# A change to a kernel

A Trainium2 kernel in Tile. Each change is traced through the code before it is run; then its result is given, and at the end why.

## The inputs

From the reference program:

~~~python
D_MODEL = 2048
BATCH = 1
SEQ = 256
DEPTH = 2
N_MEM = 256
EPS = 1e-6
SC_WIDTH = 1024
SC_KERNEL = 3
SSD_HEADS = 32
SSD_HEAD_DIM = 64
SSD_WIDTH = SSD_HEADS * SSD_HEAD_DIM
SSD_STATE = 128
SSD_GROUPS = 4
SSD_CONV = 4
SSD_CHUNK = 128
SSD_CONV_DIM = SSD_WIDTH + 2 * SSD_GROUPS * SSD_STATE
DT_MIN = 0.001
DT_MAX = 0.1
MLA_HEADS = 16
MLA_Q_RANK = 768
MLA_KV_RANK = 512
MLA_NOPE = 128
MLA_ROPE = 64
MLA_V = 128
MLA_WIDTH = MLA_HEADS * MLA_V
ROPE_THETA = 10000.0
Q_BLOCK = 128
MEM_HEADS = 4
MEM_HEAD_DIM = 128
MEM_WIDTH = MEM_HEADS * MEM_HEAD_DIM
EVEN_SPLITS = (SC_WIDTH, SC_WIDTH, SC_WIDTH, SC_WIDTH,
               SSD_WIDTH, SSD_CONV_DIM, SSD_HEADS, MEM_WIDTH, MEM_WIDTH)
EVEN_IN = sum(EVEN_SPLITS)
EVEN_OUT = SC_WIDTH + SSD_WIDTH + MEM_WIDTH
ODD_SPLITS = (MLA_Q_RANK, MLA_KV_RANK, MLA_ROPE, MLA_WIDTH, MEM_WIDTH, MEM_WIDTH)
ODD_IN = sum(ODD_SPLITS)
ODD_OUT = MLA_WIDTH + MEM_WIDTH
kernel_name = "hybrid_shortconv_ssd_mla_memory"
~~~

## The kernel

This version passes the check below. Parts that the changes do not touch are left out, as marked.

~~~python
from contextlib import ExitStack
import numpy as np
import concourse.bass as bass
import concourse.tile as tile
from concourse import mybir
from concourse.masks import make_identity
from concourse._compat import with_exitstack
F32 = mybir.dt.float32
F32R = mybir.dt.float32r
BF16 = mybir.dt.bfloat16
I32 = mybir.dt.int32
AF = mybir.ActivationFunctionType
ALU = mybir.AluOpType
AX = mybir.AxisListType
P = 128
T = 256
D = 2048
EPS = 1e-6
NEG = -1.0e30
MAGIC = 12582912.0
SPLIT_AHEAD = 2
LOAD_AHEAD = 2
SUB = 1024
RAW = 2048
N_SLOTS = 51
_COLS = {}
_NCOL = 0
# ... lines 28 to 31 left out
_SSD_B = 16
_SSD_C = 20
# ... lines 34 to 39 left out
    for _ in range(5):
# ... lines 41 to 45 left out
class _Stream:
    def __init__(self, nc, pool, raw_bufs, w_bufs):
        self.nc, self.pool, self.raw_bufs, self.w_bufs = nc, pool, raw_bufs, w_bufs
        self.units, self.subs, self.raws = [], [], []
        self.n_load = self.n_split = 0
    def add(self, src, step, kts, mm, post, name, sub=SUB):
        n = src.shape[1]
        assert n == step * kts
        ui = len(self.units)
        first = len(self.subs)
        off = 0
        while off < n:
            ln = min(RAW, n - off)
            ri = len(self.raws)
            self.raws.append(dict(src=src[:, off:off + ln], n=ln, name=f"{name}r{off}"))
            so = 0
            while so < ln:
                sl = min(sub, ln - so)
                self.subs.append(dict(raw=ri, off=so, n=sl, k0=(off + so) // step, step=step, name=f"{name}_{off + so}"))
                so += sl
            off += ln
        self.units.append(dict(first=first, last=len(self.subs), kts=kts, mm=mm, post=post, name=name))
    def _load(self, upto):
        while self.n_load < min(upto, len(self.raws)):
            r = self.raws[self.n_load]
            t = self.pool.tile([P, RAW], F32, name=f"raw_{r['name']}", tag="raw", bufs=self.raw_bufs)
# ... lines 72 to 80 left out
    def _split(self, upto):
        while self.n_split < min(upto, len(self.subs)):
# ... lines 83 to 86 left out
            h = self.pool.tile([P, SUB], F32R, name=f"wh_{s['name']}", tag="wh", bufs=self.w_bufs)
            l = self.pool.tile([P, SUB], F32R, name=f"wl_{s['name']}", tag="wl", bufs=self.w_bufs)
# ... lines 89 to 92 left out
    def prefetch(self):
        self._load(LOAD_AHEAD)
    def run(self):
        live = []
        for u in self.units:
            acc = None
            for si in range(u["first"], u["last"]):
                s = self.subs[si]
                self._split(si + 1 + min(SPLIT_AHEAD, 2 * si))
                self._load(s["raw"] + 1 + LOAD_AHEAD)
                st = s["step"]
                for kk in range(s["n"] // st):
                    k = s["k0"] + kk
                    acc = u["mm"](acc, k, k == 0, k == u["kts"] - 1,
                                  s["h"][:, kk * st:(kk + 1) * st], s["l"][:, kk * st:(kk + 1) * st])
                live = [g for g in live if next(g, self) is not self]
            g = u["post"](acc)
            if g is not None and next(g, self) is not self:
                live.append(g)
        while live:
            live = [g for g in live if next(g, self) is not self]
@with_exitstack
def trunk_kernel(ctx, tc, a, out):
    nc = tc.nc
    V, A, G, PE = nc.vector, nc.scalar, nc.gpsimd, nc.tensor
    cst = ctx.enter_context(tc.tile_pool(name="cst", bufs=1))
    slot = ctx.enter_context(tc.tile_pool(name="slot", bufs=N_SLOTS))
    wp = ctx.enter_context(tc.tile_pool(name="wp", bufs=1))
    tp = ctx.enter_context(tc.tile_pool(name="tp", bufs=2))
    pmm = ctx.enter_context(tc.tile_pool(name="pmm", bufs=3, space=bass.MemoryType.PSUM))
    pat = ctx.enter_context(tc.tile_pool(name="pat", bufs=3, space=bass.MemoryType.PSUM))
    pyy = ctx.enter_context(tc.tile_pool(name="pyy", bufs=2, space=bass.MemoryType.PSUM))
    def S(name, dt=F32):
        return slot.tile([P, 512], dt, name=name, tag="s")
    def tmp(name, tag, bufs=2, shape=(P, T), dt=F32):
        return tp.tile(list(shape), dt, name=name, tag=tag, bufs=bufs)
    stream = _Stream(nc, wp, 3, 4)
    ups = []
    for i in range(3):
        u_ = cst.tile([P, T + 4], F32, name=f"up{i}")
        G.memset(u_[:, 0:3], 0.0)
        ups.append(u_)
    def next_up():
        ups.append(ups.pop(0))
        return ups[-1]
    warm = cst.tile([P, 1], F32, name="warm")
    V.memset(warm, 0.0)
    A.activation(warm, warm, AF.Tanh)
    cols = cst.tile([P, _NCOL], F32, name="cols")
    A.dma_start(cols, a["cols"])
    def col(name, i=0, n=P):
        return cols[:n, _COLS[name] + i:_COLS[name] + i + 1]
    c0 = _COLS["cv_w"]
    G.tensor_scalar(cols[:, c0:c0 + 120], cols[:, c0:c0 + 120], 0.5, None, ALU.mult)
    ident = cst.tile([P, P], F32, name="ident")
    make_identity(nc, ident)
    identb = cst.tile([P, P], BF16, name="identb")
    G.tensor_copy(identb, ident)
    ones = cst.tile([P, P], F32, name="ones")
    G.memset(ones, 1.0)
    dbc = cst.tile([P, 32], F32, name="dbc")
    A.dma_start(dbc, a["ssd_d"].partition_broadcast(P))
    mask_qk = cst.tile([P, P], BF16, name="mask_qk")
    G.memset(mask_qk, 0.0)
    G.affine_select(out=mask_qk, in_=mask_qk, compare_op=ALU.is_ge, fill=NEG, base=0, pattern=[[-1, P]],
                    channel_multiplier=1)
    mask_kq = cst.tile([P, 2, P], BF16, name="mask_kq")
    G.memset(mask_kq, 0.0)
    G.affine_select(out=mask_kq, in_=mask_kq, compare_op=ALU.is_ge, fill=NEG, base=0, pattern=[[0, 2], [1, P]],
                    channel_multiplier=-1)
    sel = cst.tile([64, 32], F32R, name="sel")
    G.tensor_copy(sel[0:32], ident[0:32, 0:32])
    G.tensor_copy(sel[32:64], ident[32:64, 32:64])
    perm = cst.tile([P, 4, 32], F32, name="perm")
    for i in range(4):
        G.tensor_copy(perm[:, i, :], ident[:, (i ^ 1) * 32:(i ^ 1) * 32 + 32])
    perm = perm.rearrange("p a b -> p (a b)")
    dram = ctx.enter_context(tc.tile_pool(name="dram", bufs=1, space=bass.MemoryType.DRAM))
    x1d = [dram.tile([P, 4 * T], F32, name=f"x1d{g}") for g in range(4)]
    def rsqrt(ssq, n, out):
        m = ssq.shape[1]
        v = tmp("nv", "nv", 2, (P, 4))[:, :m]
        V.tensor_scalar(v, ssq, 1.0 / n, EPS, ALU.mult, ALU.add)
        f = tmp("nf", "nf", 2, (P, 4))[:, :m]
        V.tensor_copy(f, v.bitcast(I32))
        V.tensor_scalar(f, f, -0.5, 1597463007.0, ALU.mult, ALU.add)
        yi = tmp("ni", "ni", 2, (P, 4), I32)[:, :m]
        V.tensor_copy(yi, f)
        y = yi.bitcast(F32)
        for i in range(4):
            V.tensor_tensor(f, y, y, ALU.mult)
            V.scalar_tensor_tensor(f, f, -0.5, v, ALU.mult, ALU.mult)
            nxt = out if i == 3 else tmp("ny", "ny", 3, (P, 4))[:, :m]
            V.scalar_tensor_tensor(nxt, f, 1.5, y, ALU.add, ALU.mult)
            y = nxt
    def rcol(accs, n, name):
        pc = pat.tile([P, 2], F32, name=f"{name}_pc", tag="at")
        for i in range(2):
            for k, acc in enumerate(accs):
                PE.matmul(pc[:, i:i + 1], acc[:, i * P:(i + 1) * P], ones[:, 0:1], start=k == 0, stop=k == len(accs) - 1)
        r = tmp(f"{name}_r", "rcol", 3, (P, 2))
        rsqrt(pc, n, r)
        return r
    def rbcast(r, name, tag="rb", bufs=2):
        pb = pat.tile([P, T], F32, name=f"{name}_pb", tag="at")
        for i in range(2):
            dg = tmp("dg", "dg", 2, (P, P))
            V.tensor_scalar(dg, ident, r[:, i:i + 1], None, ALU.mult)
            PE.matmul(pb[:, i * P:(i + 1) * P], ones, dg, start=True, stop=True)
        rb = tmp(name, tag, bufs)
        A.copy(rb, pb)
        return rb
    def hl(dst, src):
        A.copy(dst[:, 0:T], src)
        V.tensor_tensor(dst[:, T:2 * T], src, dst.bitcast(F32)[:, 0:T], ALU.subtract)
    def mm_st(x, m=P):
        def f(ps, k, first, last, wh, wl):
            if ps is None:
                ps = pmm.tile([P, 512], F32, name="ps_mm", tag="mm")
            PE.matmul(ps[:m], wh, x[k], start=first, stop=False)
            PE.matmul(ps[:m, 0:T], wl, x[k][:, 0:T], start=False, stop=last)
            return ps
        return f
    def mm_tm(x):
        def f(ps, k, first, last, wh, wl):
            if ps is None:
                ps = [pmm.tile([P, 512], F32, name=f"ps_tm{i}", tag="mm") for i in range(2)]
            for i in range(2):
                h, l = x[k][:, i * P:(i + 1) * P], x[k][:, T + i * P:T + (i + 1) * P]
                PE.matmul(ps[i], h, wh, start=first, stop=False)
                PE.matmul(ps[i], h, wl, start=False, stop=False)
                PE.matmul(ps[i], l, wh, start=False, stop=last)
            return ps
        return f
    def ev(ps, dst, m=P, scale=None):
        s1 = tmp("s1", "s1", 3)
        if scale is None:
            A.copy(s1[:m], ps[:m, T:2 * T])
            V.tensor_tensor(dst, ps[:m, 0:T], s1[:m], ALU.add)
        else:
            A.mul(s1[:m], ps[:m, T:2 * T], scale)
            V.scalar_tensor_tensor(dst, ps[:m, 0:T], scale, s1[:m], ALU.mult, ALU.add)
    def silu(zh, name, dst=None):
        th = tmp(f"{name}_th", "th", 2)
        A.activation(th, zh, AF.Tanh)
        zs = tmp(name, "zs", 2) if dst is None else dst
        V.scalar_tensor_tensor(zs, th, 1.0, zh, ALU.add, ALU.mult)
        return zs
    memx = []
    x0 = []
    def load_mem(at):
        if at % 1024 == 0:
            i = at // 1024
            memx.append(S(f"memx{i}"))
            nc.sync.dma_start(memx[i], a["memT"][:, 2 * i * T:(2 * i + 2) * T])
    stream.hook = load_mem
    def load_x():
        for i in range(8):
            x0.append(S(f"x0_{i}"))
            nc.sync.dma_start(x0[i], a["xT"][:, 2 * i * T:(2 * i + 2) * T])
    class _Lazy:
        def __init__(self, n, ahead, make):
            self.t, self.n, self.ahead, self.make = [], n, ahead, make
        def __getitem__(self, k):
            while len(self.t) < min(self.n, k + 1 + self.ahead):
                self.t.append(self.make(len(self.t)))
            return self.t[k]
    st = {}
    def make_mem(k):
        src = memx[k // 2][:, (k % 2) * T:(k % 2 + 1) * T]
        t = S(f"memHL{k}", F32R)
        A.activation(t[:, 0:T], src, AF.Copy, scale=col("mem_g", k))
        V.scalar_tensor_tensor(t[:, T:2 * T], src, col("mem_g", k), t.bitcast(F32)[:, 0:T], ALU.mult, ALU.subtract)
        if k % 2 == 1:
            sq = S("msq")
            G.tensor_tensor(sq, memx[k // 2], memx[k // 2], ALU.mult)
            if k == 1:
                st["macc"] = sq
            else:
                G.tensor_tensor(st["macc"], st["macc"], sq, ALU.add)
        return t
    memHL = _Lazy(16, 2, make_mem)
    hHL = []
    def x_norm():
        acc = S("xacc")
        for i in range(8):
            if i == 0:
                load_x()
                A.square(acc, x0[i])
            else:
                sq = S("sq2")
                A.square(sq, x0[i])
                G.tensor_tensor(acc, acc, sq, ALU.add)
        for _ in range(4):
            yield
        rc = rcol([acc[:, 0:T], acc[:, T:2 * T]], D, "r0")
        yield
        r0 = rbcast(rc, "r0b")
        for k in range(16):
            hn = tmp("hn", "hn", 2)
            V.scalar_tensor_tensor(hn, x0[k // 2][:, (k % 2) * T:(k % 2 + 1) * T], col("g0", k), r0, ALU.mult, ALU.mult)
            hh = S(f"h{k}", F32R)
            hl(hh, hn)
            hHL.append(hh)
    kT = {}
    vm = {}
    def rope_tables():
        rs_ = [S(f"rp{i}") for i in range(3)]
        R_ = lambda i: rs_[i // 2][:, (i % 2) * T:(i % 2 + 1) * T]
        pi_ = S("posi", I32)[:, 0:T]
        nc.sync.dma_start(pi_, a["pos"].partition_broadcast(P))
        ang = R_(0)
        V.tensor_copy(ang, pi_)
        yield
        G.tensor_scalar(ang, ang, col("inv"), None, ALU.mult)
        aH = S("angH", F32R)[:, 0:T]
        V.tensor_copy(aH, ang)
        aL = R_(1)
        aHf = aH.bitcast(F32)
        G.tensor_tensor(aL, ang, aHf, ALU.subtract)
        cs = _inv_2pi_pieces()
        f = R_(2)
        G.tensor_scalar(f, aHf, cs[4], None, ALU.mult)
        t1, t2 = R_(3), R_(4)
        for src, i, rnd in ((aL, 3, 0), (aHf, 3, 0), (aL, 2, 0), (aHf, 2, 1), (aL, 1, 1), (aHf, 1, 1), (aL, 0, 1), (aHf, 0, 1)):
            G.tensor_scalar(t1, src, cs[i], None, ALU.mult)
            if rnd:
                G.tensor_scalar(t2, t1, MAGIC, None, ALU.add)
                G.tensor_scalar(t2, t2, MAGIC, None, ALU.subtract)
                G.tensor_tensor(t1, t1, t2, ALU.subtract)
            G.tensor_tensor(f, f, t1, ALU.add)
            yield
            yield
        G.tensor_scalar(t2, f, MAGIC, None, ALU.add)
        G.tensor_scalar(t2, t2, MAGIC, None, ALU.subtract)
        G.tensor_tensor(f, f, t2, ALU.subtract)
        yield
        V.tensor_scalar(f, f, 0.4999999, -0.4999999, ALU.min, ALU.max)
        sn = cst.tile([P, T], F32, name="sinT")
        cs_ = cst.tile([P, T], F32, name="cosT")
        A.activation(sn, f, AF.Sin, scale=2 * np.pi)
        A.activation(t1, f, AF.Sin, scale=np.pi)
        G.tensor_scalar(sn, sn, col("sgn"), None, ALU.mult)
        G.tensor_tensor(t1, t1, t1, ALU.mult)
        G.tensor_scalar(cs_, t1, -2.0, 1.0, ALU.mult, ALU.add)
        st["sin"], st["cos"] = sn, cs_
    def mem_norm():
        acc = st["macc"]
        rc = rcol([acc[:, 0:T], acc[:, T:2 * T]], D, "rmc")
        st["rmc"] = rc
        yield
        st["rm"] = rbcast(rc, "rm", "rm", 1)
    def put_k(l, j, ps):
        if j % 2 == 0:
            kT[l, j // 2] = S(f"kT{l}_{j}")
        k = kT[l, j // 2][:, (j % 2) * T:(j % 2 + 1) * T]
        ev(ps, k)
        return k
    def post_k0(pss):
        ks = [put_k(0, j, ps) for j, ps in enumerate(pss)]
        yield from x_norm()
        yield
        yield from mem_norm()
        yield
        for k in ks:
            V.tensor_tensor(k, k, st["rm"], ALU.mult)
    def post_k1(j):
        def f(ps):
            k = put_k(1, j, ps)
            V.tensor_tensor(k, k, st["rm"], ALU.mult)
        return f
    def post_v(l):
        def f(ps):
            vm[l] = []
            for i in range(2):
                v = S(f"vm{l}_{i}")
                A.mul(v, ps[i], st["rmc"][:, i:i + 1])
                vm[l].append(v)
        return f
    def mm_k0(pss, k, first, last, wh, wl):
        if pss is None:
            pss = [(pmm if i < 2 else pyy).tile([P, 512], F32, name=f"ps_k0{i}", tag="mm" if i < 2 else "py") for i in range(4)]
        for i in range(4):
            PE.matmul(pss[i], wh[:, i * P:(i + 1) * P], memHL[k], start=first, stop=False)
            PE.matmul(pss[i][:, 0:T], wl[:, i * P:(i + 1) * P], memHL[k][:, 0:T], start=False, stop=last)
        return pss
    stream.add(a["wk0"][0], 512, 16, mm_k0, post_k0, "wk0", sub=512)
    stream.add(a["wv0"][0], 512, 16, mm_tm(memHL), post_v(0), "wv0")
    for j in range(4):
        stream.add(a["wk1"][j], P, 16, mm_st(memHL), post_k1(j), f"wk1_{j}")
    stream.add(a["wv1"][0], 512, 16, mm_tm(memHL), post_v(1), "wv1")
    yHL = {}
    def post_dt(ps):
        ds = [S(f"dts{i}") for i in range(3)]
        D_ = lambda i, n=T: ds[i // 2][0:32, (i % 2) * T:(i % 2) * T + n]
# ... lines 388 to 390 left out
        na = D_(1)
        V.scalar_tensor_tensor(na, v, -1.0, v, ALU.mult, ALU.min)
        u = D_(2)
        A.activation(u, na, AF.Exp)
# ... lines 395 to 404 left out
        V.scalar_tensor_tensor(q, q, 2.0, u, ALU.mult, ALU.mult)
        dt = D_(2)
        V.scalar_tensor_tensor(dt, v, 0.0, q, ALU.max, ALU.add)
        na_ = tmp("nega", "nega", 1, (32, 1))
        A.activation(na_, col("a_log", 0, 32), AF.Exp)
        dA = D_(0)
        V.tensor_scalar(dA, dt, na_, -1.0, ALU.mult, ALU.mult)
        ac = D_(3)
        for c in range(2):
            V.tensor_tensor_scan(ac[:, c * P:(c + 1) * P], ones[:32], dA[:, c * P:(c + 1) * P], 0.0, ALU.mult, ALU.add)
        e1 = D_(4, P)
        A.activation(e1, ac[:, P:T], AF.Exp)
        acHL = S("acHL", F32R)[0:64, 0:384]
        lo = S("aclo")[0:32, 0:384]
        A.copy(acHL[0:32, 0:T], ac)
        A.copy(acHL[0:32, T:384], e1)
        V.tensor_tensor(lo[:, 0:T], ac, acHL.bitcast(F32)[0:32, 0:T], ALU.subtract)
        V.tensor_tensor(lo[:, T:384], e1, acHL.bitcast(F32)[0:32, T:384], ALU.subtract)
        A.copy(acHL[32:64, :], lo)
        de = D_(1, P)
        A.activation(de, ac[:, 0:P], AF.Exp, bias=ac[:, P - 1:P], scale=-1.0)
        V.tensor_tensor(de, de, dt[:, 0:P], ALU.mult)
        yield
        yield
        yield
        yield
        yield
        yield
        pt = pat.tile([P, 160], F32, name="pt_dt", tag="at")
        for i, src in enumerate((ac[:, 0:P], ac[:, P:T], dt[:, 0:P], dt[:, P:T], de)):
            PE.transpose(pt[:, i * 32:(i + 1) * 32], src, ident[:32, :32])
        nac = cst.tile([P, 64], F32, name="nac")
        A.mul(nac, pt[:, 0:64], -1.0)
        dtt = cst.tile([P, 96], F32, name="dtt")
        A.copy(dtt, pt[:, 64:160])
        st["acHL"], st["nac"], st["dtt"] = acHL, nac, dtt
    def conv(up, j, taps, wname, dst, bias=None):
        if bias is None:
            V.tensor_scalar(dst, up[:, taps - 1:taps - 1 + T], col(wname, j * taps + taps - 1), None, ALU.mult)
        else:
            V.tensor_scalar(dst, up[:, taps - 1:taps - 1 + T], col(wname, j * taps + taps - 1), bias, ALU.mult, ALU.add)
        for t in range(taps - 2, -1, -1):
            V.scalar_tensor_tensor(dst, up[:, t:t + T], col(wname, j * taps + t), dst, ALU.mult, ALU.add)
    def conv_silu(ps, j, dst):
        up = next_up()
        ev(ps, up[:, 3:3 + T])
        c = tmp("cv", "ta", 2)
        conv(up, j, 4, "cv_w", c, col("cv_b", j))
        th = tmp("cth", "th", 2)
        A.activation(th, c, AF.Tanh)
        V.scalar_tensor_tensor(dst, th, 1.0, c, ALU.add, ALU.mult)
    Bt, Ct, cbT, Btok = {}, {}, {}, {}
    def post_B(g):
        def f(ps):
            if g % 2 == 0:
                Bt[g] = S(f"Bt{g}")
                Bt[g + 1] = Bt[g][:, T:2 * T]
                Bt[g] = Bt[g][:, 0:T]
            conv_silu(ps, _SSD_B + g, Bt[g])
            yield
            yield
            pt = pat.tile([P, P], F32, name="ptB", tag="at")
            PE.transpose(pt, Bt[g][:, 0:P], ident)
            if g == 0:
                Bk = S("Btok")
                for i in range(4):
                    Btok[i] = Bk[:, i * P:(i + 1) * P]
            A.copy(Btok[g], pt)
        return f
    def post_C(g):
        def f(ps):
            if g % 2 == 0:
                Ct[g] = S(f"Ct{g}")
                Ct[g + 1] = Ct[g][:, T:2 * T]
                Ct[g] = Ct[g][:, 0:T]
                cbT[g] = S(f"cbT{g}")
                cbT[g + 1] = cbT[g][:, T:2 * T]
                cbT[g] = cbT[g][:, 0:T]
            conv_silu(ps, _SSD_C + g, Ct[g])
            yield
            yield
            pc = pat.tile([P, T], F32, name="pcb", tag="at")
            for c in range(2):
                PE.matmul(pc[:, c * P:(c + 1) * P], Bt[g][:, c * P:(c + 1) * P], Ct[g][:, c * P:(c + 1) * P],
                          start=True, stop=True)
            A.copy(cbT[g], pc)
        return f
    def post_xs(j):
        def f(ps):
            g, jj = j // 4, j % 4
            if jj == 0:
                st["py"] = [pyy.tile([P, 512], F32, name=f"py{g}_{c}", tag="py") for c in range(2)]
                st["xsd"] = [S(f"xsd{g}_{c}") for c in range(2)]
            py, xsd = st["py"], st["xsd"]
            xs = tmp("xs", "xs", 2)
            conv_silu(ps, j, xs)
            ms, css = [], []
            dtt = st["dtt"]
            for hh in range(2):
                h = 2 * j + hh
                pb = pat.tile([P, 384], F32, name="pb", tag="at")
                PE.matmul(pb, sel[:, h:h + 1].to_broadcast([64, P]), st["acHL"], start=True, stop=False)
                PE.matmul(pb[:, 0:T], identb, mask_kq.rearrange("p a b -> p (a b)"), start=False, stop=True)
                m = tmp("m", "m", 4)
                for c in range(2):
                    A.activation(m[:, c * P:(c + 1) * P], pb[:, c * P:(c + 1) * P], AF.Exp,
                                 bias=st["nac"][:, c * 32 + h:c * 32 + h + 1])
                G.tensor_tensor(m, m, cbT[g], ALU.mult)
                cs = tmp("cs", "cs", 4, (P, P))
                V.tensor_tensor(cs, pb[:, T:384], Ct[g][:, P:T], ALU.mult)
                ms.append(m)
                css.append(cs)
            yield
            yield
            pt = pat.tile([P, 2, 2, 64], F32, name="ptx", tag="at")
            for c in range(2):
                PE.transpose(pt[:, c].rearrange("p h d -> p (h d)"), xs[:, c * P:(c + 1) * P], ident)
            xd = tmp("xd", "xd", 2, (P, 2, 2, 64))
            bc = lambda ap: ap.unsqueeze(2).to_broadcast([P, 2, 64])
            for c in range(2):
                V.tensor_tensor(xd[:, c], pt[:, c], bc(dtt[:, c * 32 + 2 * j:c * 32 + 2 * j + 2]), ALU.mult)
                V.tensor_tensor(xsd[c][:, jj * P:(jj + 1) * P].rearrange("p (h d) -> p h d", h=2), pt[:, c],
                                bc(dbc[:, 2 * j:2 * j + 2]), ALU.mult)
            xe = tmp("xe", "xe", 2, (P, 2, 64))
            V.tensor_tensor(xe, pt[:, 0], bc(dtt[:, 64 + 2 * j:64 + 2 * j + 2]), ALU.mult)
            yield
            pse = pat.tile([P, P], F32, name="pse", tag="at")
            PE.matmul(pse, Btok[g], xe.rearrange("p h d -> p (h d)"), start=True, stop=True)
            se = tmp("se", "se", 2, (P, P))
            A.copy(se, pse)
            for hh in range(2):
                o = slice(jj * P + hh * 64, jj * P + hh * 64 + 64)
                PE.matmul(py[0][:, o], ms[hh][:, 0:P], xd[:, 0, hh, :], start=True, stop=True)
                PE.matmul(py[1][:, o], ms[hh][:, P:T], xd[:, 1, hh, :], start=True, stop=False)
                PE.matmul(py[1][:, o], css[hh], se[:, hh * 64:(hh + 1) * 64], start=False, stop=True)
        return f
    def post_z(g):
        def f(ps):
            py, xsd = st["py"], st["xsd"]
            zs = []
            for c in range(2):
                th = S("zth")
                A.activation(th, ps[c], AF.Tanh, scale=0.5)
                V.scalar_tensor_tensor(th, th, 1.0, ps[c], ALU.add, ALU.mult)
                zs.append(th)
            yield
            yield
            ssq_ = tmp("gss", "gss", 2, (P, 2))
            for c in range(2):
                V.tensor_tensor(xsd[c], py[c], xsd[c], ALU.add)
                V.scalar_tensor_tensor(xsd[c], xsd[c], 0.5, zs[c], ALU.mult, ALU.mult)
                A.activation(zs[c], xsd[c], AF.Square, accum_out=ssq_[:, c:c + 1])
            rg = tmp("grg", "grg", 2, (P, 2))
            rsqrt(ssq_, 512, rg)
            for c in range(2):
                V.tensor_scalar(xsd[c], xsd[c], rg[:, c:c + 1], None, ALU.mult)
            yield
            yield
            for i in range(2):
                pt = pat.tile([P, 2, T], F32, name="ptg", tag="at")
                for e in range(2):
                    for c in range(2):
                        PE.transpose(pt[:, e, c * P:(c + 1) * P], xsd[c][:, (2 * i + e) * P:(2 * i + e + 1) * P], ident)
                for e in range(2):
                    jj = 4 * g + 2 * i + e
                    t = S(f"yb{jj}", F32R)
                    yHL[jj] = t
                    A.activation(t[:, 0:T], pt[:, e], AF.Copy, scale=col("ssd_g", jj))
                    V.scalar_tensor_tensor(t[:, T:2 * T], pt[:, e], col("ssd_g", jj), t.bitcast(F32)[:, 0:T],
                                           ALU.mult, ALU.subtract)
        return f
    def attn_mem(l, j, q, key):
        k = kT[l, j // 2][:, (j % 2) * T:(j % 2 + 1) * T]
        ps = pat.tile([P, 2, T], F32, name="ps_s", tag="at")
# ... lines 579 to 581 left out
        V.tensor_reduce(nm, ps, AX.X, ALU.max, negate=True)
# ... lines 583 to 591 left out
        pt = pat.tile([P, 2, T], F32, name="ps_pt", tag="at")
        for i in range(2):
            for b in range(2):
                PE.transpose(pt[:, b, i * P:(i + 1) * P], p[:, i, b * P:(b + 1) * P], ident)
        pT = S("pT").rearrange("p (i t) -> p i t", t=T)
        V.tensor_copy(pT, pt)
        yield
        po = pyy.tile([P, T], F32, name="po", tag="py")
# ... lines 600 to 605 left out
    MS = 128 ** -0.5
    def post_mq0(j):
        def f(ps):
            q = tmp("q", "q", 3)
            ev(ps, q, scale=MS)
            yield
            yield from attn_mem(0, j, q, 16 + j)
        return f
    def post_mz0(j):
        def f(ps):
            zh = tmp("zh", "zh", 2)
            ev(ps, zh, scale=0.5)
            st["zm", 16 + j] = silu(zh, "zs")
        return f
    def post_scv(j):
        def f(ps):
            v = tmp("scv", "xs", 2)
            ev(ps, v)
            st["scv"] = v
            if j == 0:
                yield from rope_tables()
        return f
    def post_scc(ps):
        c = tmp("scc", "ta", 2)
        ev(ps, c)
        up = next_up()
        V.tensor_tensor(up[:, 3:3 + T], c, st["scv"], ALU.mult)
        st["up"] = up[:, 1:]
    def post_scb(j):
        def f(ps):
            b = tmp("scb", "ta", 2)
            ev(ps, b)
            cv = tmp("sccv", "yd", 2)
            conv(st["up"], j, 3, "sc_w", cv)
            V.tensor_tensor(cv, cv, b, ALU.mult)
            st["scy"] = cv
        return f
    def post_scz(j):
        def f(ps):
            zh = tmp("zh", "zh", 2)
            ev(ps, zh, scale=0.5)
            zs = silu(zh, "zs")
            t = tmp("sct", "hn", 2)
            V.tensor_tensor(t, st["scy"], zs, ALU.mult)
            yHL[20 + j] = S(f"ya{j}", F32R)
            hl(yHL[20 + j], t)
        return f
    w0 = a["w_in0"]
    stream.add(a["w_dt"], 32, 16, mm_st(hHL, 32), post_dt, "dt")
    xb0 = 32
    for g in range(4):
# ... lines 657 to 673 left out
        def f(ps):
            if j % 4 == 0:
                st["xr"] = [S(f"xr{j}_{i}") for i in range(2)]
                for i in range(2):
                    nc.sync.dma_start(st["xr"][i], a["xT"][:, (j + 2 * i) * T:(j + 2 * i + 2) * T])
            x = st["xr"][(j % 4) // 2][:, (j % 2) * T:(j % 2 + 1) * T]
            V.tensor_tensor(x, ps[:, 0:T], x, ALU.add)
            V.tensor_tensor(x, ps[:, T:2 * T], x, ALU.add)
            hh = S(f"h1_{j}", F32R)
            A.activation(hh[:, 0:T], x, AF.Copy, scale=col("g1", j))
            V.scalar_tensor_tensor(hh[:, T:2 * T], x, col("g1", j), hh.bitcast(F32)[:, 0:T], ALU.mult, ALU.subtract)
            h1.append(hh)
            if j % 2 == 1:
                A.dma_start(x1d[j // 4][:, (j % 4 - 1) * T:(j % 4 + 1) * T], st["xr"][(j % 4) // 2])
            if j == 0:
                st["xacc"] = tmp("x1acc", "gacc", 2)
                A.square(st["xacc"], x)
            else:
                sq = tmp("sq", "sq", 2)
                A.square(sq, x)
                G.tensor_tensor(st["xacc"], st["xacc"], sq, ALU.add)
            if j == 15:
                yield
                st["r1"] = rbcast(rcol([st["xacc"]], D, "x1"), "r1", "rm", 1)
        return f
    class _Y:
        def __getitem__(self, k):
            return yHL[k]
    for j in range(16):
        stream.add(a["w_out0"][j], P, 28, mm_st(_Y()), post_x1(j), f"wo0_{j}")
    def evr(ps, dst, m=P, scale=None):
        t = tmp("evr", "ta", 2)
        ev(ps, t[:m], m, scale)
        G.tensor_tensor(dst, t[:m], st["r1"][:m], ALU.mult)
    y1 = {}
    cHL = {"q": [], "kv": []}
    def post_c(which, j, n, gname):
        def f(ps):
            if j % 2 == 0:
                st["cr", which, j // 2] = S(f"cr{which}{j}")
            c = st["cr", which, j // 2][:, (j % 2) * T:(j % 2 + 1) * T]
            evr(ps, c)
            if j == 0:
                st["cacc"] = tmp("cacc", "gacc", 2)
                A.square(st["cacc"], c)
            else:
                sq = tmp("sq", "sq", 2)
                A.square(sq, c)
                G.tensor_tensor(st["cacc"], st["cacc"], sq, ALU.add)
            if j == n - 1:
                acc = st["cacc"]
                yield
                r = rbcast(rcol([acc], n * P, "c"), "rc")
                for i in range(n):
                    t = tmp("ct", "hn", 2)
                    V.scalar_tensor_tensor(t, st["cr", which, i // 2][:, (i % 2) * T:(i % 2 + 1) * T], col(gname, i), r,
                                           ALU.mult, ALU.mult)
                    hh = S(f"c{which}HL{i}", F32R)
                    hl(hh, t)
                    cHL[which].append(hh)
        return f
    def rope(src, dst):
        pr = pat.tile([P, T], F32, name="prope", tag="at")
        PE.matmul(pr, perm, src, start=True, stop=True)
        t = tmp("rop", "yd", 2)
        V.tensor_tensor(t, pr, st["sin"], ALU.mult)
        u = tmp("rop2", "xs", 2)
        G.tensor_tensor(u, src, st["cos"], ALU.mult)
        G.tensor_tensor(dst, t, u, ALU.add)
    def post_kr(ps):
        k = tmp("kr", "zh", 2)
        evr(ps, k)
        kr = cst.tile([P, T], F32, name="krot")
        yield
        rope(k, kr)
        st["kr"] = kr
    def post_mq1(j):
        def f(ps):
            q = tmp("q", "q", 3)
            evr(ps, q, scale=MS)
            yield
            yield from attn_mem(1, j, q, 100 + j)
        return f
    def post_mz1(j):
        def f(ps):
            zh = tmp("zh", "zh", 2)
            evr(ps, zh, scale=0.5)
            st["zm", 100 + j] = silu(zh, "zs")
        return f
    w1 = a["w_in1"]
    for j in range(6):
        stream.add(w1[j], P, 16, mm_st(h1), post_c("q", j, 6, "gq"), f"cq{j}")
    for j in range(4):
        stream.add(w1[6 + j], P, 16, mm_st(h1), post_c("kv", j, 4, "gkv"), f"ckv{j}")
    stream.add(w1[10], P, 16, mm_st(h1), post_kr, "kr")
    for j in range(4):
        stream.add(w1[27 + j], P, 16, mm_st(h1), post_mq1(j), f"mq1_{j}")
        stream.add(w1[31 + j], P, 16, mm_st(h1), post_mz1(j), f"mz1_{j}")
    AS = 192 ** -0.5
    def post_uqn(h):
        def f(ps):
            if h % 2 == 0:
                st["qnp"] = S(f"qn{h}")
            q = st["qnp"][:, (h % 2) * T:(h % 2 + 1) * T]
            ev(ps, q, scale=AS)
            st["qn", h] = q
        return f
    def post_uqr(i):
        def f(ps):
            q = tmp("uqr", "zh", 2)
            ev(ps, q, scale=AS)
            qr = tmp("uqrr", "q", 3)
            yield
            rope(q, qr)
            st["qr", i] = qr
        return f
    def post_uk(h, then):
        def f(ps):
            if h % 2 == 0:
                st["knp"] = S(f"kn{h}")
            k = st["knp"][:, (h % 2) * T:(h % 2 + 1) * T]
            ev(ps, k)
            st["kn", h] = k
            yield
            yield from then(h)
        return f
    def post_uv(g):
        def f(ps):
            st["v", g] = []
            for i in range(2):
                v = S(f"v{g}_{i}")
                A.copy(v, ps[i])
                st["v", g].append(v)
        return f
    def mla(h):
# ... lines 809 to 812 left out
        ps = pat.tile([P, 384], F32, name="ps_l", tag="at")
# ... lines 814 to 831 left out
        pt = pat.tile([P, 384], F32, name="ps_lt", tag="at")
# ... lines 833 to 837 left out
        po = pyy.tile([P, T], F32, name="pol", tag="py")
        v = st["v", h // 4]
        hs = slice((h % 4) * P, (h % 4 + 1) * P)
        PE.matmul(po, v[0][:, hs], pT[:, 0:T], start=True, stop=False)
        PE.matmul(po[:, P:T], v[1][:, hs], pT[:, T:384], start=False, stop=True)
        y = tmp("yl", "hn", 2)
        V.tensor_tensor(y, po, zs, ALU.mult)
        yHL[200 + h] = S(f"yl{h}", F32R)
        hl(yHL[200 + h], y)
    def post_zc(h):
        def f(ps):
            zh = tmp("zh", "zh", 2)
            evr(ps, zh, scale=0.5)
            if h % 2 == 0:
                st["zcp"] = S(f"zc{h}")
            st["zc", h] = silu(zh, "zs", dst=st["zcp"][:, (h % 2) * T:(h % 2 + 1) * T])
        return f
    for h in range(16):
        stream.add(w1[11 + h], P, 16, mm_st(h1), post_zc(h), f"zc{h}")
    for i in range(8):
        if i % 2 == 0:
            stream.add(a["w_uv"][i // 2], 512, 4, mm_tm(cHL["kv"]), post_uv(i // 2), f"uv{i}")
        stream.add(a["w_uqr"][i], P, 6, mm_st(cHL["q"]), post_uqr(i), f"uqr{i}")
        for h in (2 * i, 2 * i + 1):
            stream.add(a["w_uqn"][h], P, 6, mm_st(cHL["q"]), post_uqn(h), f"uqn{h}")
            stream.add(a["w_uk"][h], P, 4, mm_st(cHL["kv"]), post_uk(h, mla), f"uk{h}")
    x1t = [[None] * 4 for _ in range(2)]
    ssq = cst.tile([P, 2, 4], F32, name="ssq")
    class _Y1:
        def __getitem__(self, k):
            return yHL[100 + k] if k < 4 else yHL[200 + k - 4]
    def post_o(g):
        def f(ps):
            gfin = S(f"gf{g}")
            nc.sync.dma_start(gfin, a["gf"][:, g * 512:(g + 1) * 512].partition_broadcast(P))
            xts = []
            xg = [S(f"xg{g}_{i}") for i in range(2)]
            for i in range(2):
                nc.sync.dma_start(xg[i], x1d[g][:, 2 * i * T:(2 * i + 2) * T])
            for i in range(2):
                pt = pat.tile([P, 512], F32, name="pt_x", tag="at")
                for c in range(4):
                    PE.transpose(pt[:, c * P:(c + 1) * P], xg[c // 2][:, (c % 2) * T + i * P:(c % 2) * T + (i + 1) * P], ident)
                xt = S(f"x1t{g}_{i}")
                A.copy(xt, pt)
                xts.append(xt)
            for i in range(2):
                xt = xts[i]
                V.tensor_tensor(xt, ps[i], xt, ALU.add)
                jk = S("jk")
                A.activation(jk, xt, AF.Square, accum_out=ssq[:, i, g:g + 1])
                V.tensor_tensor(xt, xt, gfin, ALU.mult)
                x1t[i][g] = xt
            if g == 3:
                rf = tmp("rf", "rmc", 1, (P, 2))
                V.tensor_reduce(rf, ssq, AX.X, ALU.add)
                rsqrt(rf, D, rf)
                for i in range(2):
                    for gg in range(4):
                        xt = x1t[i][gg]
                        if gg % 2 == 0:
                            V.tensor_scalar(xt, xt, rf[:, i:i + 1], None, ALU.mult)
                        else:
                            A.mul(xt, xt, rf[:, i:i + 1])
                        (nc.sync if gg % 2 == 0 else A).dma_start(out[i * P:(i + 1) * P, gg * 512:(gg + 1) * 512], xt)
        return f
    for g in range(4):
        stream.add(a["w_out1"][g], 512, 20, mm_tm(_Y1()), post_o(g), f"wo1_{g}")
    stream.run()
def _pack_st(w):
    k, c = w.shape
    return np.ascontiguousarray(w.reshape(k // P, P, c // P, P).transpose(2, 1, 0, 3).reshape(c // P, P, k))
def _pack_tm(w):
    k, c = w.shape
    return np.ascontiguousarray(w.reshape(k // P, P, c // 512, 512).transpose(2, 1, 0, 3).reshape(c // 512, P, (k // P) * 512))
def _pack_x(x):
    t, d = x.shape
    return np.ascontiguousarray(x.T.reshape(d // P, P, t).transpose(1, 0, 2).reshape(P, (d // P) * t))
def _vec(v):
    return v.reshape(-1, P).T
def _inv_freq():
    return (10000.0 ** (-np.arange(32) / 32)).astype(np.float32)
def _layout(i):
# ... lines 921 to 927 left out
    wo0 = f("w_out0")
    wo1 = f("w_out1")
    def conv_cols(w):
        taps, c = w.shape
        return w.reshape(taps, c // P, P).transpose(2, 1, 0).reshape(P, (c // P) * taps)
    def pad(v):
        r = np.zeros((P, 1), np.float32)
        r[:v.shape[0], 0] = v
        return r
    cols = np.concatenate([
# ... lines 938 to 940 left out
        np.tile(_inv_freq(), 4)[:, None], np.tile(np.repeat(np.array([-1.0, 1.0], np.float32), 32), 2)[:, None]],
# ... lines 942 to 962 left out
def kernel(**inputs):
# ... lines 964 to 967 left out
    for name, v in _layout(inputs).items():
        arrays[f"in_{name}_dram"] = v
        args[name] = nc.dram_tensor(f"in_{name}_dram", v.shape, mybir.dt.from_np(v.dtype), kind="ExternalInput").ap()
    out = nc.dram_tensor("out_0_dram", (T, D), F32, kind="ExternalOutput").ap()
# ... lines 972 to 976 left out
~~~

## The check

Each version is built for the chip and then run in the instruction-level simulator with its race detector on. The run must end, and the outputs must be finite and agree with the reference within bounds. A version can fail by a data race, a semaphore race, a deadlock, NaN or inf, wrong values, a read of memory that it has not written, or a refusal by the build. The simulator fills memory that was never written with NaN and refuses most reads of bytes that still belong to an earlier tile. Tile gives a tile its slot at its first write; tiles of one tag take their slots in the order in which the code first writes them, while other ready work may be reordered; a deadlock over slots is found when the kernel is built. The race detector takes semaphore waits and drains, with what follows from them, as order. Queue order serves between TensorE's matmuls and transposes, except in the row-tile case below; on another engine it does not order a compute instruction's write after an earlier compute instruction's read, whatever the distance. It also counts as data races, when nothing orders them, two engines on one PSUM bank and 32-partition quadrant, reads included; two matmuls from different row tiles of one tiling mode into one bank and quadrant; and two Pool instructions in which different Q7 cores both read or both write the same 16 partitions, the cores being counted from each operand's start partition. A wait on an engine's compute instruction covers its earlier compute instructions. Most reads of SBUF or PSUM bytes last written under another tensor's name are refused, padding included.

## Change 1, to the kernel above

~~~diff
--- before.py
+++ after.py
@@ -156,10 +156,6 @@
     G.memset(mask_qk, 0.0)
     G.affine_select(out=mask_qk, in_=mask_qk, compare_op=ALU.is_ge, fill=NEG, base=0, pattern=[[-1, P]],
                     channel_multiplier=1)
-    mask_kq = cst.tile([P, 2, P], BF16, name="mask_kq")
-    G.memset(mask_kq, 0.0)
-    G.affine_select(out=mask_kq, in_=mask_kq, compare_op=ALU.is_ge, fill=NEG, base=0, pattern=[[0, 2], [1, P]],
-                    channel_multiplier=-1)
     sel = cst.tile([64, 32], F32R, name="sel")
     G.tensor_copy(sel[0:32], ident[0:32, 0:32])
     G.tensor_copy(sel[32:64], ident[32:64, 32:64])
@@ -179,10 +175,10 @@
         yi = tmp("ni", "ni", 2, (P, 4), I32)[:, :m]
         V.tensor_copy(yi, f)
         y = yi.bitcast(F32)
-        for i in range(4):
+        for i in range(3):
             V.tensor_tensor(f, y, y, ALU.mult)
             V.scalar_tensor_tensor(f, f, -0.5, v, ALU.mult, ALU.mult)
-            nxt = out if i == 3 else tmp("ny", "ny", 3, (P, 4))[:, :m]
+            nxt = out if i == 2 else tmp("ny", "ny", 3, (P, 4))[:, :m]
             V.scalar_tensor_tensor(nxt, f, 1.5, y, ALU.add, ALU.mult)
             y = nxt
     def rcol(accs, n, name):
@@ -273,27 +269,30 @@
         return t
     memHL = _Lazy(16, 2, make_mem)
     hHL = []
-    def x_norm():
+    def x_square():
         acc = S("xacc")
         for i in range(8):
             if i == 0:
-                load_x()
                 A.square(acc, x0[i])
             else:
                 sq = S("sq2")
                 A.square(sq, x0[i])
-                G.tensor_tensor(acc, acc, sq, ALU.add)
-        for _ in range(4):
-            yield
+                V.tensor_tensor(acc, acc, sq, ALU.add)
+        st["xacc"] = acc
+    def x_norm():
+        acc = st["xacc"]
         rc = rcol([acc[:, 0:T], acc[:, T:2 * T]], D, "r0")
         yield
         r0 = rbcast(rc, "r0b")
+        yield
         for k in range(16):
             hn = tmp("hn", "hn", 2)
             V.scalar_tensor_tensor(hn, x0[k // 2][:, (k % 2) * T:(k % 2 + 1) * T], col("g0", k), r0, ALU.mult, ALU.mult)
             hh = S(f"h{k}", F32R)
             hl(hh, hn)
             hHL.append(hh)
+            if k % 4 == 3:
+                yield
     kT = {}
     vm = {}
     def rope_tables():
@@ -306,7 +305,7 @@
         yield
         G.tensor_scalar(ang, ang, col("inv"), None, ALU.mult)
         aH = S("angH", F32R)[:, 0:T]
-        V.tensor_copy(aH, ang)
+        G.tensor_copy(aH, ang)
         aL = R_(1)
         aHf = aH.bitcast(F32)
         G.tensor_tensor(aL, ang, aHf, ALU.subtract)
@@ -327,11 +326,15 @@
         G.tensor_scalar(t2, t2, MAGIC, None, ALU.subtract)
         G.tensor_tensor(f, f, t2, ALU.subtract)
         yield
-        V.tensor_scalar(f, f, 0.4999999, -0.4999999, ALU.min, ALU.max)
+        G.tensor_scalar(f, f, 0.4999999, -0.4999999, ALU.min, ALU.max)
+        for _ in range(4):
+            yield
         sn = cst.tile([P, T], F32, name="sinT")
         cs_ = cst.tile([P, T], F32, name="cosT")
         A.activation(sn, f, AF.Sin, scale=2 * np.pi)
         A.activation(t1, f, AF.Sin, scale=np.pi)
+        yield
+        yield
         G.tensor_scalar(sn, sn, col("sgn"), None, ALU.mult)
         G.tensor_tensor(t1, t1, t1, ALU.mult)
         G.tensor_scalar(cs_, t1, -2.0, 1.0, ALU.mult, ALU.add)
@@ -350,12 +353,14 @@
         return k
     def post_k0(pss):
         ks = [put_k(0, j, ps) for j, ps in enumerate(pss)]
-        yield from x_norm()
+        x_square()
         yield
         yield from mem_norm()
         yield
         for k in ks:
             V.tensor_tensor(k, k, st["rm"], ALU.mult)
+        yield
+        yield from x_norm()
     def post_k1(j):
         def f(ps):
             k = put_k(1, j, ps)
@@ -372,6 +377,8 @@
     def mm_k0(pss, k, first, last, wh, wl):
         if pss is None:
             pss = [(pmm if i < 2 else pyy).tile([P, 512], F32, name=f"ps_k0{i}", tag="mm" if i < 2 else "py") for i in range(4)]
+        if k == 8:
+            load_x()
         for i in range(4):
             PE.matmul(pss[i], wh[:, i * P:(i + 1) * P], memHL[k], start=first, stop=False)
             PE.matmul(pss[i][:, 0:T], wl[:, i * P:(i + 1) * P], memHL[k][:, 0:T], start=False, stop=last)
@@ -414,12 +421,10 @@
             V.tensor_tensor_scan(ac[:, c * P:(c + 1) * P], ones[:32], dA[:, c * P:(c + 1) * P], 0.0, ALU.mult, ALU.add)
         e1 = D_(4, P)
         A.activation(e1, ac[:, P:T], AF.Exp)
-        acHL = S("acHL", F32R)[0:64, 0:384]
-        lo = S("aclo")[0:32, 0:384]
+        acHL = S("acHL", F32R)[0:64, 0:T]
+        lo = S("aclo")[0:32, 0:T]
         A.copy(acHL[0:32, 0:T], ac)
-        A.copy(acHL[0:32, T:384], e1)
         V.tensor_tensor(lo[:, 0:T], ac, acHL.bitcast(F32)[0:32, 0:T], ALU.subtract)
-        V.tensor_tensor(lo[:, T:384], e1, acHL.bitcast(F32)[0:32, T:384], ALU.subtract)
         A.copy(acHL[32:64, :], lo)
         de = D_(1, P)
         A.activation(de, ac[:, 0:P], AF.Exp, bias=ac[:, P - 1:P], scale=-1.0)
@@ -430,13 +435,13 @@
         yield
         yield
         yield
-        pt = pat.tile([P, 160], F32, name="pt_dt", tag="at")
-        for i, src in enumerate((ac[:, 0:P], ac[:, P:T], dt[:, 0:P], dt[:, P:T], de)):
+        pt = pat.tile([P, 192], F32, name="pt_dt", tag="at")
+        for i, src in enumerate((ac[:, 0:P], ac[:, P:T], dt[:, 0:P], dt[:, P:T], de, e1)):
             PE.transpose(pt[:, i * 32:(i + 1) * 32], src, ident[:32, :32])
         nac = cst.tile([P, 64], F32, name="nac")
         A.mul(nac, pt[:, 0:64], -1.0)
-        dtt = cst.tile([P, 96], F32, name="dtt")
-        A.copy(dtt, pt[:, 64:160])
+        dtt = cst.tile([P, 128], F32, name="dtt")
+        A.copy(dtt, pt[:, 64:192])
         st["acHL"], st["nac"], st["dtt"] = acHL, nac, dtt
     def conv(up, j, taps, wname, dst, bias=None):
         if bias is None:
@@ -495,25 +500,26 @@
             if jj == 0:
                 st["py"] = [pyy.tile([P, 512], F32, name=f"py{g}_{c}", tag="py") for c in range(2)]
                 st["xsd"] = [S(f"xsd{g}_{c}") for c in range(2)]
-            py, xsd = st["py"], st["xsd"]
-            xs = tmp("xs", "xs", 2)
+                st["xe"] = S(f"xe{g}")
+            py, xsd, xe = st["py"], st["xsd"], st["xe"]
+            xs = tmp("xs", "xs", 3)
             conv_silu(ps, j, xs)
-            ms, css = [], []
+            ms = []
             dtt = st["dtt"]
             for hh in range(2):
                 h = 2 * j + hh
-                pb = pat.tile([P, 384], F32, name="pb", tag="at")
-                PE.matmul(pb, sel[:, h:h + 1].to_broadcast([64, P]), st["acHL"], start=True, stop=False)
-                PE.matmul(pb[:, 0:T], identb, mask_kq.rearrange("p a b -> p (a b)"), start=False, stop=True)
+                pb = pat.tile([P, T], F32, name="pb", tag="at")
+                PE.matmul(pb, sel[:, h:h + 1].to_broadcast([64, P]), st["acHL"], start=True, stop=True)
                 m = tmp("m", "m", 4)
                 for c in range(2):
                     A.activation(m[:, c * P:(c + 1) * P], pb[:, c * P:(c + 1) * P], AF.Exp,
                                  bias=st["nac"][:, c * 32 + h:c * 32 + h + 1])
+                m3 = m.rearrange("p (c q) -> p c q", c=2)
+                G.affine_select(out=m3, in_=m3, compare_op=ALU.is_ge, fill=0.0, base=0, pattern=[[0, 2], [1, P]],
+                                channel_multiplier=-1)
                 G.tensor_tensor(m, m, cbT[g], ALU.mult)
-                cs = tmp("cs", "cs", 4, (P, P))
-                V.tensor_tensor(cs, pb[:, T:384], Ct[g][:, P:T], ALU.mult)
                 ms.append(m)
-                css.append(cs)
+            yield
             yield
             yield
             pt = pat.tile([P, 2, 2, 64], F32, name="ptx", tag="at")
@@ -525,18 +531,25 @@
                 V.tensor_tensor(xd[:, c], pt[:, c], bc(dtt[:, c * 32 + 2 * j:c * 32 + 2 * j + 2]), ALU.mult)
                 V.tensor_tensor(xsd[c][:, jj * P:(jj + 1) * P].rearrange("p (h d) -> p h d", h=2), pt[:, c],
                                 bc(dbc[:, 2 * j:2 * j + 2]), ALU.mult)
-            xe = tmp("xe", "xe", 2, (P, 2, 64))
-            V.tensor_tensor(xe, pt[:, 0], bc(dtt[:, 64 + 2 * j:64 + 2 * j + 2]), ALU.mult)
-            yield
-            pse = pat.tile([P, P], F32, name="pse", tag="at")
-            PE.matmul(pse, Btok[g], xe.rearrange("p h d -> p (h d)"), start=True, stop=True)
-            se = tmp("se", "se", 2, (P, P))
-            A.copy(se, pse)
+            V.tensor_tensor(xe[:, jj * P:(jj + 1) * P].rearrange("p (h d) -> p h d", h=2), pt[:, 0],
+                            bc(dtt[:, 64 + 2 * j:64 + 2 * j + 2]), ALU.mult)
+            yield
             for hh in range(2):
                 o = slice(jj * P + hh * 64, jj * P + hh * 64 + 64)
-                PE.matmul(py[0][:, o], ms[hh][:, 0:P], xd[:, 0, hh, :], start=True, stop=True)
-                PE.matmul(py[1][:, o], ms[hh][:, P:T], xd[:, 1, hh, :], start=True, stop=False)
-                PE.matmul(py[1][:, o], css[hh], se[:, hh * 64:(hh + 1) * 64], start=False, stop=True)
+                for c in range(2):
+                    PE.matmul(py[c][:, o], ms[hh][:, c * P:(c + 1) * P], xd[:, c, hh, :], start=True, stop=True)
+            if jj == 3:
+                pse = pat.tile([P, 512], F32, name="pse", tag="at")
+                PE.matmul(pse, Btok[g], xe, start=True, stop=True)
+                se = S(f"se{g}")
+                A.copy(se, pse)
+                yield
+                yo = pat.tile([P, 8, 64], F32, name="pyo", tag="at")
+                PE.matmul(yo.rearrange("p h d -> p (h d)"), Ct[g][:, P:T], se, start=True, stop=True)
+                yo_ = S(f"yo{g}")
+                V.tensor_tensor(yo_.rearrange("p (h d) -> p h d", h=8), yo,
+                                dtt[:, 96 + 8 * g:104 + 8 * g].unsqueeze(2).to_broadcast([P, 8, 64]), ALU.mult)
+                G.tensor_tensor(xsd[1], xsd[1], yo_, ALU.add)
         return f
     def post_z(g):
         def f(ps):
@@ -619,7 +632,7 @@
         return f
     def post_scv(j):
         def f(ps):
-            v = tmp("scv", "xs", 2)
+            v = tmp("scv", "xs", 3)
             ev(ps, v)
             st["scv"] = v
             if j == 0:
@@ -737,7 +750,7 @@
         PE.matmul(pr, perm, src, start=True, stop=True)
         t = tmp("rop", "yd", 2)
         V.tensor_tensor(t, pr, st["sin"], ALU.mult)
-        u = tmp("rop2", "xs", 2)
+        u = tmp("rop2", "xs", 3)
         G.tensor_tensor(u, src, st["cos"], ALU.mult)
         G.tensor_tensor(dst, t, u, ALU.add)
     def post_kr(ps):
@@ -866,21 +879,48 @@
     class _Y1:
         def __getitem__(self, k):
             return yHL[100 + k] if k < 4 else yHL[200 + k - 4]
+    def prep_o(g):
+        gfin = S(f"gf{g}")
+        nc.sync.dma_start(gfin, a["gf"][:, g * 512:(g + 1) * 512].partition_broadcast(P))
+        xg = [S(f"xg{g}_{i}") for i in range(2)]
+        for i in range(2):
+            nc.sync.dma_start(xg[i], x1d[g][:, 2 * i * T:(2 * i + 2) * T])
+        xts = []
+        for i in range(2):
+            pt = pat.tile([P, 512], F32, name="pt_x", tag="at")
+            for c in range(4):
+                PE.transpose(pt[:, c * P:(c + 1) * P], xg[c // 2][:, (c % 2) * T + i * P:(c % 2) * T + (i + 1) * P], ident)
+            xt = S(f"x1t{g}_{i}")
+            A.copy(xt, pt)
+            xts.append(xt)
+        st["o", g] = (gfin, xts)
+    def mm_o(g):
+        y1 = _Y1()
+        late = 12 if g == 3 else 20
+        held = []
+        def one(ps, i, k, first, last, wh, wl):
+            h, l = y1[k][:, i * P:(i + 1) * P], y1[k][:, T + i * P:T + (i + 1) * P]
+            PE.matmul(ps[i], h, wh, start=first, stop=False)
+            PE.matmul(ps[i], h, wl, start=False, stop=False)
+            PE.matmul(ps[i], l, wh, start=False, stop=last)
+        def f(ps, k, first, last, wh, wl):
+            if ps is None:
+                ps = [pmm.tile([P, 512], F32, name=f"ps_o{i}", tag="mm") for i in range(2)]
+            if k == 6:
+                prep_o(g)
+            one(ps, 0, k, first, last, wh, wl)
+            if k < late:
+                one(ps, 1, k, first, last, wh, wl)
+            else:
+                held.append((k, first, last, wh, wl))
+                if last:
+                    for e in held:
+                        one(ps, 1, *e)
+            return ps
+        return f
     def post_o(g):
         def f(ps):
-            gfin = S(f"gf{g}")
-            nc.sync.dma_start(gfin, a["gf"][:, g * 512:(g + 1) * 512].partition_broadcast(P))
-            xts = []
-            xg = [S(f"xg{g}_{i}") for i in range(2)]
-            for i in range(2):
-                nc.sync.dma_start(xg[i], x1d[g][:, 2 * i * T:(2 * i + 2) * T])
-            for i in range(2):
-                pt = pat.tile([P, 512], F32, name="pt_x", tag="at")
-                for c in range(4):
-                    PE.transpose(pt[:, c * P:(c + 1) * P], xg[c // 2][:, (c % 2) * T + i * P:(c % 2) * T + (i + 1) * P], ident)
-                xt = S(f"x1t{g}_{i}")
-                A.copy(xt, pt)
-                xts.append(xt)
+            gfin, xts = st["o", g]
             for i in range(2):
                 xt = xts[i]
                 V.tensor_tensor(xt, ps[i], xt, ALU.add)
@@ -888,21 +928,22 @@
                 A.activation(jk, xt, AF.Square, accum_out=ssq[:, i, g:g + 1])
                 V.tensor_tensor(xt, xt, gfin, ALU.mult)
                 x1t[i][g] = xt
-            if g == 3:
-                rf = tmp("rf", "rmc", 1, (P, 2))
-                V.tensor_reduce(rf, ssq, AX.X, ALU.add)
-                rsqrt(rf, D, rf)
-                for i in range(2):
-                    for gg in range(4):
-                        xt = x1t[i][gg]
-                        if gg % 2 == 0:
-                            V.tensor_scalar(xt, xt, rf[:, i:i + 1], None, ALU.mult)
+                if g == 3:
+                    rf = tmp("rf", "rf", 2, (P, 1))
+                    V.tensor_reduce(rf, ssq[:, i], AX.X, ALU.add)
+                    rsqrt(rf, D, rf)
+                    for gg in (3, 0, 1, 2):
+                        xo = x1t[i][gg]
+                        if gg == 2:
+                            G.tensor_scalar(xo, xo, rf, None, ALU.mult)
+                        elif gg == 0:
+                            A.mul(xo, xo, rf)
                         else:
-                            A.mul(xt, xt, rf[:, i:i + 1])
-                        (nc.sync if gg % 2 == 0 else A).dma_start(out[i * P:(i + 1) * P, gg * 512:(gg + 1) * 512], xt)
+                            V.tensor_scalar(xo, xo, rf, None, ALU.mult)
+                        (A if gg == 0 else nc.sync).dma_start(out[i * P:(i + 1) * P, gg * 512:(gg + 1) * 512], xo)
         return f
     for g in range(4):
-        stream.add(a["w_out1"][g], 512, 20, mm_tm(_Y1()), post_o(g), f"wo1_{g}")
+        stream.add(a["w_out1"][g], 512, 20, mm_o(g), post_o(g), f"wo1_{g}")
     stream.run()
 def _pack_st(w):
     k, c = w.shape
~~~

### Trace

1. Hunks in order.
- `mask_kq` is removed.
- `rsqrt`: 3 Newton trips, tag `ny`.
- `x_norm` is split into `x_square` (adds on V) and `x_norm` (5 more yields).
- `rope_tables`: a copy into the F32R tile `aH` and the clamp move to G; more yields.
- `post_k0`: new order; `load_x()` moves to `mm_k0` at `k == 8` (8 slots of tag `s` earlier).
- `post_dt`: `acHL`, `lo` shrink to T columns; `pt` 192 wide, `dtt` 128 wide, `e1` transposed.
- `post_xs`: mask matmul gone, `affine_select` after the Exp; tag `xs` bufs 3; `xe`, `se`, `yo_` become `s` tiles; one more yield.
- tag `xs` in `post_scv` and `rope`: bufs 3.
- `prep_o`, `mm_o`: new; for g = 3, `late = 12` and `held`; tags `wh`, `wl`, `mm`, `at`.
- `post_o`: per-i `rf`, stores reordered.

2. Tags `wh`/`wl`: `_Stream(nc, wp, 3, 4)` gives `w_bufs = 4`. Unit `wo1_3` has step 512 and 20 k-tiles, 10240 columns. With `RAW = 2048` and `SUB = 1024` that is 5 raws and 10 subs s0..s9, sub si holding k = 2i and 2i+1. For g = 0..2, `late = 20`, so `k < late` always holds and both `one` calls run at once, as in `mm_tm`.

3. For g = 3: k = 0..11 (s0..s5) issue both i. For k = 12..19 only `one(ps, 0, ...)` issues, and `held.append((k, first, last, wh, wl))` keeps the slices. The i = 1 matmuls issue under `if last:`, after i = 0 of k = 19. So the last reader of s6 (k = 12, 13) is traced after the i = 0 matmuls on s9. The subs live together at that point are s6, s7, s8, s9: four `wh` and four `wl` tiles.

4. Do four live tiles plus the split-ahead exceed 4 slots? `self._split(si + 1 + min(SPLIT_AHEAD, 2 * si))` is capped by `min(upto, len(self.subs))`, and `wo1_3` is the last unit, so nothing follows s9.
- At s6 the split of s8 is traced; it needs the slot of s4, whose readers (k = 8, 9) are already issued.
- At s7 the split of s9 is traced; it needs the slot of s5, readers k = 10, 11, both i issued since 11 < 12.
- At s8 and s9 nothing is split.
Exactly 4 of 4 slots, no cycle. The writing lines of `_split` and `_load` are left out; a raw tile is read by the split, not by the held matmuls. `ps[0]` and `ps[1]` are separate `mm` tiles; `ps[1]` got `start=first` at k = 0 and ends with `stop=last` from the held entry k = 19. Sums are complete.

5. `prep_o(g)` at k = 6 reads `x1d[g]`, written in `post_x1` long before, and takes 5 `s` tiles and 2 `at` tiles, each freed by `A.copy(xt, pt)`. `post_o` reads `st["o", g]` after the unit. `rsqrt(rf, D, rf)` reads `ssq` only in its first line and writes `out` at i = 2; aliasing is harmless. `ssq[:, i]` has all four g columns written once g = 3 writes its own. `G.tensor_scalar(xo, xo, rf, ...)` uses SBUF only.

6. Generator timing of `post_k0`. `hHL` must hold 16 entries before unit `dt`. Count of `next` calls: one at post (to the first yield); `mem_norm` yield (2), yield (3), yield after the k scaling (4), `x_norm` yield after `rcol` (5), after `rbcast` (6), four loop yields (7 to 10), end (11). Available: `wv0` 8 subs, `wk1_0..3` 2 subs each, `wv1` 8 subs, 24 steps. `st["rmc"]` is set at call 2 and `st["rm"]` at call 3, inside `wv0`, ahead of `post_v(0)` and `post_k1`. `x0` is filled at k = 8, before `x_square`. These names all exist in time.

7. Slot count near there: 16 `memHL`, 8 `x0`, `xacc`, `macc`, 2 `kT`, transient `sq2`/`msq`, then 16 `h`, with `vm`/`kT` growing to 8. About 16 + 16 + 8 + a few, while `x0` tiles are released pair by pair; near 51 but `x0` and `xacc` leave as `h` tiles arrive. `load_x` at k = 8 holds 8 `x0` beside at most 16 `memHL` and 8 `memx`: 32 plus. No shortage shows. SBUF: `xs` grows 1 KiB, `dtt` 128 B; tags `cs`, `xe`, `se` and `mask_kq` go. Net smaller.

8. `post_dt`: `e1` is `D_(4, P)`, [32, 128], written by `A.activation(e1, ac[:, P:T], AF.Exp)`; its transpose lands in `pt[:, 160:192]`, so `dtt[:, 96:128]` is exp(ac) per token and head. `dtt[:, 96 + 8 * g:104 + 8 * g]` picks heads 8g..8g+7, which are j = 4g..4g+3. `yo` = C^T·state per token, scaled by that column: the same term as the old `css` path. `pse` and `yo` are 512 fp32, one bank each.

9. The Exp in `post_xs`. `pb[p, q]` = ac of head h at token q, broadcast over partitions; bias `nac` = −ac at token p. The argument is ac[q] − ac[p]. `dA` = dt·exp(a_log)·(−1) is negative and `ac` is its running sum, so it falls along the chunk. For q ≥ p the argument is ≤ 0. For q < p it is positive, up to |ac[127] − ac[0]|. The removed `PE.matmul(pb[:, 0:T], identb, mask_kq...)` added `NEG` there before the Exp, giving 0. Now the raw positive value reaches `A.activation(m[...], pb[...], AF.Exp, bias=...)`.

10. Does it overflow? fp32 exp overflows above about 88.7. Over 127 steps that needs a mean dt·A above 0.70 for one head. `DT_MAX = 0.1` bounds the bias part only; dt is softplus of a projection plus bias, so token values spread above it. The values of `a_log` are in neither the printed constants nor lines; with A of order 10 and dt near 0.1, the sum is about 127, past the limit. Among 32 heads and 2 chunks such a head is likely. `m` then holds inf below the diagonal, and `G.affine_select(out=m3, in_=m3, ... fill=0.0 ...)` reads it. The select keeps q − p ≥ 0 and fills 0 elsewhere, so the inf is replaced rather than multiplied, and outputs could stay finite. But inf is written by ScalarE and read by GpSimd on the way, which is the failure named in E.

11. Remaining timing in `post_xs`: for jj = 3 the `G.tensor_tensor(xsd[1], xsd[1], yo_, ALU.add)` is traced at call 6; `post_z` reads `xsd[c]` at its call 3, after a `z` unit of 8 subs. The unit order is left out; if `z` follows `xs` jj = 3, five steps fall within those 8 subs. Tag `m` has 4 slots, 2 per j; j's matmuls are traced at call 5, four subs later, while unit j+2 posts after four subs of 2-sub units, just after the live step. It fits. `py[c][:, o]` each use `start=True, stop=True` on disjoint columns, so cleared bits do no harm.

12. Engine moves: `G.tensor_copy(aH, ang)` writes F32R from GpSimd as `G.tensor_copy(sel[0:32], ...)` does for an F32R tile, SBUF to SBUF on full partitions. Three Newton trips from a seed of about 3.5 % error give 2e-3, 5e-6, then fp32 rounding.

13. Weighing: the held matmuls fit 4 slots exactly, so no build deadlock is found; the slot margin of tag `s` is a lesser risk. The first fault met is the unmasked Exp of step 10, independent of schedule but dependent on input size. The forecast is inf on the way; a pass remains possible if no head overflows or the selected-away inf is tolerated.

Verdict before the run: it produces NaN or inf (chance of passing: 35 in 100).

### Result

The version produced NaN or inf.

~~~text
NonfiniteError: dt.float32@pb_1792_set:[[256, 128], [1, 128]]_acted has 2689 nonfinite elements, 16.412353515625%
~~~

## Trying a fix

Steps 9 and 10 found this fault. The message names the Exp that reads a `pb` tile: 2689 of one chunk's 128 by 128 elements, 16.41 percent, are nonfinite. A repair must bound the argument before `AF.Exp`; the later `affine_select` still supplies the zeros.

~~~diff
--- before.py
+++ after.py
@@ -513,6 +513,7 @@
                 m = tmp("m", "m", 4)
                 for c in range(2):
-                    A.activation(m[:, c * P:(c + 1) * P], pb[:, c * P:(c + 1) * P], AF.Exp,
-                                 bias=st["nac"][:, c * 32 + h:c * 32 + h + 1])
+                    V.tensor_scalar(m[:, c * P:(c + 1) * P], pb[:, c * P:(c + 1) * P],
+                                    st["nac"][:, c * 32 + h:c * 32 + h + 1], 0.0, ALU.add, ALU.min)
+                A.activation(m, m, AF.Exp)
                 m3 = m.rearrange("p (c q) -> p c q", c=2)
                 G.affine_select(out=m3, in_=m3, compare_op=ALU.is_ge, fill=0.0, base=0, pattern=[[0, 2], [1, P]],
~~~

With `ALU.min` against 0.0 every Exp argument is at most 0, so its result is at most 1. Kept entries, q at or after p, already had arguments at or below 0 apart from rounding. No tile or slot is added, and `m` is handed from V to A to G, which Tile orders. The remaining risk is a second fault hidden by the first, in the moved adds, the held matmuls or the new `yo` path; their traced orders and sums hold. Chance of passing: 86 in 100.

The patched version passed the check.

The pass confirms that holding the argument at or below 0 removes the nonfinite Exp results; the patched version was not run on a chip. The patch cures the fault; the mask matmul stays removed and the later select stays. It gives up the bias fused into the Exp: each head gains two VectorE steps between `pb` and ScalarE. Masking `pb` before the Exp, as before the change, would also serve. The forecast's word that orders hold rests partly on the left-out unit order. No hunk was tested alone.

## Why change 1 failed

The rule that decides comes from the message: a nonfinite activation result ends the run at once, before any later select. Before the change the `identb` × `mask_kq` matmul protected this Exp, by adding `NEG` at q < p.

On a chip, `fill=0.0` would likely replace the overflowed elements before the multiply by `cbT[g]`, since only q < p overflows. That is not run and not settled.

The trace in hindsight. Steps 9 and 10 decided it: the sign of ac[q] − ac[p] and the removed `NEG` matmul. Step 1 is loose on yields: `x_norm` gains five but loses four, and `post_xs` gains two at `jj == 3`. The "E" of step 10 names nothing printed here; the check itself lists NaN or inf as a failure.

Step 10 rested on a guess at the size of `a_log`, which is not printed. The run confirms that the limit is passed, and that inf selected away later is not tolerated. Step 4 rested partly on left-out lines of `_split` and `_load`, step 11 on the left-out unit order, and step 7 was a rough count. The patched version keeps the held matmuls, the `load_x` move and the new `s` tiles, and its pass settles those doubts for the build and the simulator.

To carry over. When a change moves a causal mask from before an Exp to after it, work out the sign and size of the Exp's argument in the masked region; a difference of cumulative sums can turn positive there and pass 88.7.
